# A change to a kernel

A Trainium2 kernel in raw Bass. Each change is traced through the code before it is run; then its result is given, and at the end why.

## The inputs

From the reference program:

~~~python
D_MODEL = 2048
BATCH = 1
SEQ = 256
DEPTH = 2
HEAD_DIM = 128
ATTN_WIDTH = D_MODEL // 2
N_Q_HEADS = ATTN_WIDTH // HEAD_DIM
N_KV_HEADS = max(1, N_Q_HEADS // 4)
GQA_GROUP = N_Q_HEADS // N_KV_HEADS
KV_WIDTH = N_KV_HEADS * HEAD_DIM
WINDOW = 128
BLOCK = 128
GMLP_WIDTH = D_MODEL - ATTN_WIDTH
GMLP_HEAD_DIM = 128
N_GMLP_HEADS = GMLP_WIDTH // GMLP_HEAD_DIM
CHUNK = 128
IN_WIDTH = ATTN_WIDTH + 2 * KV_WIDTH + 2 * GMLP_WIDTH
D_FF = 5632
CONV_WIDTH = 3
ROPE_THETA = 10000.0
EPS = 1e-6
MASK_VALUE = -1e30
DEPTH_2 = 1
CTX_LEN = 256
GRID_W = 64
N_MOD = 6
D_MIX = D_MODEL
HY_W = D_MIX // 2
HY_GROUPS = 8
HY_ORDER = 2
HY_PROJ = (HY_ORDER + 1) * HY_W
HY_CONV = 3
HY_POS_EMB = 33
HY_FILT_H = 64
HY_TARGET = 1e-2
HY_FAST = 0.3
HY_SLOW = 1.5
SSD_W = D_MIX - HY_W
SSD_HEADDIM = 64
SSD_HEADS = SSD_W // SSD_HEADDIM
SSD_GROUPS = 2
SSD_HPG = SSD_HEADS // SSD_GROUPS
SSD_STATE = 128
SSD_CONV = 3
SSD_CHUNK = 128
SSD_XBC = SSD_W + 2 * SSD_GROUPS * SSD_STATE
def setup_inputs(seed=0):
    out = dict(first_inputs(seed))
    for name, value in second_inputs(seed + 1).items():
        if name != "x":
            out[name + "_2"] = value
    return out
def setup_inputs(seed=0):
    import zlib
    import numpy as np
    out = dict(_drawn_inputs(seed))
    spreads = {}
    factors = {'norm1_g': 3.058,
     'q_norm_g': 8.0,
     'k_norm_g': 8.0,
     'sink': 8.0,
     'sgu_ln_g': 8.0,
     'sgu_ln_b': 8.0,
     'b_s': 7.067,
     'attn_out_g': 5.664,
     'sgu_out_g': 5.943,
     'norm2_g': 5.311,
     'conv_b': 8.0,
     'ctx_2': 6.403,
     'c_ctx_2': 8.0,
     'norm1_w_2': 11.172,
     'hy_conv_b_2': 37.171,
     'filt_freq_2': 2.672,
     'hy_norm_w_2': 56.856,
     'ssd_conv_b_2': 64.0,
     'ssd_d_2': 64.0,
     'ssd_norm_w_2': 56.0,
     'norm2_w_2': 11.215}
    for name, (base, spread) in spreads.items():
        noise = np.random.default_rng([zlib.crc32(name.encode()), seed]).standard_normal(out[name].shape)
        drawn = base * np.exp(spread * noise) if base else spread * noise
        out[name] = jnp.asarray(drawn.astype(out[name].dtype))
    for name, factor in factors.items():
        out[name] = (out[name] * factor).astype(out[name].dtype)
    return out
~~~

## The kernel

This version passes the check below. Parts that the changes do not touch are left out, as marked.

~~~python
import math
import numpy as np
D, TOK, TT, P = 2048, 256, 2, 128
KT = D // P
CH = 512
NS = 4
HD, NQ, NKV = 128, 8, 2
DFF = 5632
FT = DFF // P
NPAIR = DFF // CH
EPS = 1e-6
HYW = SSW = 1024
HY_EMB, HY_HID = 33, 64
NH, PH = 16, 64
# ... lines 15 to 46 left out
def program(nc, t, out):
# ... lines 48 to 54 left out
    def sb(name, shape, dtype=F32, at=None):
        size = 4 * int(np.prod(shape[1:]))
        if at is None:
            at = base[0]
            base[0] = at + (size + 31) // 32 * 32
        return nc.alloc_sbuf_tensor_at(name, shape, dtype, offset=at), at
    def sbt(name, shape, dtype=F32, at=None):
        return sb(name, shape, dtype, at)[0]
    x_sb = sbt("x_sb", [P, TT, D])
    raw, lo, hi, at_raw, at_hi = [], [], [], [], []
# ... lines 65 to 72 left out
    ident = sbt("ident_sb", [P, P])
# ... lines 74 to 98 left out
    scale2 = sbt("scale2", [P, 3, KT])
    c_parts, c_ss, c_rstd = sbt("c_parts", [P, TT, 4]), st("c_ss", TT), st("c_rstd", TT)
    dt_b = sbt("dt_b", [P, 32], at=at_band + 1280)
    a_log = sbt("a_log", [P, 32], at=at_band + 1408)
    d_res = sbt("d_res", [P, NH], at=at_band + 1792)
    filt = sbt("filt", [HY_HID, 3])
    not_first = st("not_first_sb", 1)
# ... lines 106 to 111 stand in the diff
        nonlocal a
        r = sbt(name, shape, dtype, a)
        a += 4 * int(np.prod(shape[1:]))
# ... lines 115 to 178 left out
    hc_h = sbt("hc_h", [P, KT, TOK], F32R, at(64))
    hc_f = sbt("hc_f", [P, KT, TOK], at=at(48))
    hc_l = sbt("hc_l", [P, KT, TOK], F32R, at(48))
# ... lines 182 to 208 left out
    FC = 256
# ... lines 210 to 220 left out
    g_rows = [sbt(f"g_rows{i}", [P, D], at=at(104)) for i in range(2)]
    g_diags = [sbt(f"g_diag{i}", [P, 4, P], at=(at_junk2, at_sum0)[i]) for i in range(2)]
    g_diag = g_diags[0]
    hid_h = sbt("hid_h", [P, KT, TOK], F32R, at(32))
    hid_l = sbt("hid_l", [P, KT, TOK], F32R, at(48))
    n2_f = sbt("n2_f", [P, KT, TOK], at=at(32))
    y2 = [sbt(f"y2_{i}", [P, TT, CH], at=at(88 + 4 * i)) for i in range(2)]
    res_t = [sbt(f"res_t{i}", [P, TT, CH], at=at(80 + 4 * i)) for i in range(2)]
    f_norm = sbt("f_norm", [P, D], at=at(64))
    y_sum = [sbt(f"y_sum{i}", [P, TT, CH], at=at((96, 100, 72, 76)[i])) for i in range(4)]
# ... lines 231 to 236 left out
    ps = lambda n: nc.alloc_psum_tensor(n, [P, CH], F32)
    acc = [[ps(f"acc{p}{i}") for i in range(TT)] for p in range(2)]
    tb = [ps(f"turn{i}") for i in range(2)]
    side = [ps("side0"), ps("side1")]
    sem = nc.alloc_semaphore
    w_loaded = [[sem(f"w_loaded{s}_{h}") for h in range(2)] for s in range(NS)]
    w_hi = [[sem(f"w_hi{s}_{h}") for h in range(2)] for s in range(NS)]
    w_lo = [[sem(f"w_lo{s}_{h}") for h in range(2)] for s in range(NS)]
    w_free = [[sem(f"w_free{s}_{h}") for h in range(2)] for s in range(NS)]
    acc_free = [sem(f"acc_free{p}") for p in range(2)]
    t_full = [sem(f"t_full{b}") for b in range(2)]
    t_free = [sem(f"t_free{b}") for b in range(2)]
# ... lines 249 to 252 left out
    ctx_n, gate_full, gate_rows = sem("ctx_n"), sem("gate_full"), sem("gate_rows")
# ... lines 254 to 262 left out
    ada_post, ada_mod = sem("ada_post"), sem("ada_mod")
# ... lines 264 to 274 left out
    side_full = [sem(f"side_full{b}") for b in range(2)]
    side_free = [sem(f"side_free{b}") for b in range(2)]
    gate2_s, ssd_sq, mix_s = sem("gate2_s"), sem("ssd_sq"), sem("mix_s")
# ... lines 278 to 284 stand in the diff
    O_END = [max(n for n in range(16) if O_SEQ[n][0] == c) for c in range(4)]
    O_ORDER = [["p0", "p1", "p2", "p3", "p4", "p5", "p6", "a0", "p7", "p8", "p9", "p10", "p11", "a1", "p12", "p13", "p14", "p15"]]
    O_ADA = {5: (0, 0), 6: (0, 1), 10: (1, 0), 11: (1, 1)}
    UP_ORDER = ["p0", "p1", "p2", "a0", "p3", "p4", "p5", "p6", "a1", "p7"]
    def spread(after, first):
        order = []
        for n in range(11):
            order.append(f"p{n}")
            if n in after:
                order.append(f"a{first + after.index(n)}")
# ... lines 295 to 303 left out
    ADA_LAYER, ADA_SINGLE, ADA_UP = 9, 2, 4
# ... lines 305 to 307 left out
    PRODUCT_AT, ADA_AT, UP_AT, at_ = {}, {}, [], 0
# ... lines 309 to 332 left out
    UL = U_UP + 4 * NPAIR
    assert UL % 2 == 0
    ACC, counts = {}, [1, 1]
    for l in range(2):
        uses_ = [(("in", c), c + l, 1) for c in range(7)] + [(("o", c), c + 1 + l, 1) for c in range(4)]
# ... lines 338 to 351 left out
        count, last = {"in": (4, 7), "o": (16, 1), "dn": (DN, 4)}[stage]
# ... lines 353 to 382 left out
    DT = 3
    SHARED = 4
    FIRST = [0, 4, 8, 12] + [13 + 5 * c for c in range(8)]
    OUT0 = FIRST[-1] + 5
    OUT = [(0, 2), (0, 3), (1, 2), (1, 3), (0, 0), (0, 1), (1, 0), (1, 1)] + [(c, k) for c in (2, 3) for k in range(4)]
    OUT_FIRST = [min(n for n in range(16) if OUT[n][0] == c) for c in range(4)]
    OUT_LAST = [max(n for n in range(16) if OUT[n][0] == c) for c in range(4)]
# ... lines 390 to 401 left out
    def mlp_product(n):
        return mlp_at(f"p{n}") if n < 32 else MLP_L + mlp_at(f"p{n - 32}")
# ... lines 404 to 411 left out
    def ring(n, q=0):
        return n % NS, q * (MLP_L // NS) + (R2 + n // NS)
# ... lines 414 to 425 left out
    for n in list(range(3)) + list(HY_CH):
        streams = "xc" if n < 3 else "x"
# ... lines 428 to 438 left out
    MLP_U = UL + 2 + len(order) // 2
# ... lines 440 to 448 left out
    for z, pairs in enumerate(Z_PAIRS):
        for m, p in enumerate(pairs):
            if p < 2:
                uses[p].append(("Z", z, m))
    for c in range(4):
        uses[c % 2].append(("out", c))
    USES = {u: (p, counts[p] + i) for p in range(2) for i, u in enumerate(uses[p])}
    MLP_A = [counts[p] + len(uses[p]) for p in range(2)]
# ... lines 457 to 461 left out
        side_uses[b] += [("conv", o, c) for o in range(2) for c in range(2)]
        side_uses[b] += (["root"], [])[b]
    SIDE = [{u: k for k, u in enumerate(side_uses[b])} for b in range(2)]
# ... lines 465 to 470 stand in the diff
    def dt_view(w, h):
        return w[:, 2 * h, 0:256].rearrange("p (k n) -> p k n", n=32)
    def conv_buffers(n, s):
# ... lines 474 to 478 left out
    def table_rows(l):
        r0, pairs = 0, []
        for name, n in (("norm1_g", 16), ("norm2_g", 16), ("attn_out_g", 8), ("sgu_out_g", 8)):
            pairs.append((staged[r0:r0 + n, 0], layer_rows(name, l, n)))
            r0 += n
        pairs.append((staged[r0:r0 + 8, 0], t["b_s"][ds(l, 1)].rearrange("o h p -> (o h) p")))
        pairs.append((staged[0:88, 1], layer_rows("conv_b", l, 88)))
# ... lines 486 to 491 left out
    def _(sp):
        def piece(src, s, r, n=4):
            for h in range(2):
                ks = slice(2 * h, min(2 * h + 2, n))
                sp.wait_ge(w_free[s][h], r)
# ... lines 497 to 500 left out
        sp.dma_start(ident[:], t["ident"]).then_inc(ident_in, 16)
# ... lines 502 to 591 left out
        def filter_load(s):
            o, ch = s // 4, slice(s % 4 * FC, (s % 4 + 1) * FC)
            sp.wait_ge(flt_taps, s)
            w3 = t["filt_w3_2"][0].rearrange("k (o d n) -> k o d n", o=2, d=2)
            sp.dma_start(flt_w[:], w3[:, o, :, ch]).then_inc(flt_in, 16)
            sp.dma_start(flt_decay[:], t["decay"][:, :, ch]).then_inc(flt_in, 16)
            sp.dma_start(flt_b[s % 2][:], t["hy_bias_2"][:, o, ch].to_broadcast([P, FC])).then_inc(flt_in, 16)
# ... lines 599 to 610 left out
        for j, (col, _, _) in enumerate(CHUNKS):
            if j == DT:
                s, r = ring(FIRST[j])
                for h in range(2):
                    sp.wait_ge(w_free[s][h], r)
# ... lines 616 to 632 left out
        for n in (2, 3):
            for h in range(2):
                sp.wait_ge(w_free[ring(OUT0 + n)[0]][h], ring(OUT0 + n)[1])
# ... lines 636 to 660 left out
        for i in range(TT):
            for c in range(4):
                sp.wait_ge(final_s, 4 * i + c + 1)
# ... lines 664 to 691 left out
    def _(act_):
        def split_hi(s, r, n=4):
            for h in range(2):
                ks = slice(2 * h, min(2 * h + 2, n))
                act_.wait_ge(w_loaded[s][h], r * 16)
                nc.scalar.activation(hi[s][:, ks], raw[s][:, ks], ACT.Copy).then_inc(w_hi[s][h], 1)
# ... lines 698 to 707 left out
        def layer_tables(l):
            act_.wait_ge(t_full[0], unit(l, U_TAB)[1])
            nc.scalar.activation(table[:, 0:T_CB], tb[0][:, 0:T_CB], ACT.Copy)
            nc.scalar.activation(table[:, T_CB:T_CW], tb[0][:, P:P + 88], ACT.Copy).then_inc(t_free[0], 1)
            act_.wait_ge(t_full[1], unit(l, U_TAB)[1])
            nc.scalar.activation(table[:, T_CW:].rearrange("p (k f) -> p k f", k=3),
                                 tb[1][:, 0:3 * P].rearrange("p (k f) -> p k f", k=3)[:, :, 0:88], ACT.Copy).then_inc(t_free[1], 1)
# ... lines 715 to 729 left out
        def whole_hi(names, full, dst, kt0):
            for i, u in enumerate(names):
                b, k = UNITS[u]
                act_.wait_ge(t_free[b], k + 1)
                two = slice(kt0 + 2 * i, kt0 + 2 * i + 2)
# ... lines 735 to 769 left out
        for l in range(2):
# ... lines 771 to 787 left out
            for c in range(7):
# ... lines 789 to 835 left out
                sl, r = product_place(l, "in", c, 3)
# ... lines 837 to 839 left out
                for i in range(TT):
# ... lines 841 to 844 left out
                    elif c < 3:
                        nc.scalar.activation(qk[:, i, 4 * c - 4:4 * c].rearrange("p h d -> p (h d)"), src[:], ACT.Copy, scale=root).then_inc(acc_free[p], 1)
                    else:
                        dst = gv if c < 5 else gu
                        o = CH * ((c - 3) % 2)
                        nc.scalar.activation(dst[:, i, o:o + CH], src[:], ACT.Gelu_apprx_tanh, scale=root).then_inc(acc_free[p], 1)
# ... lines 851 to 878 left out
            def gate_values(sl, r):
                act_.wait_ge(w_free[sl][1], r + 1)
                for k in range(TT):
                    nc.scalar.activation(y[1][:, k], acc[l][k][:], ACT.Copy, scale=x_rstd[:, k:k + 1]).then_inc(acc_free[l], 1)
            def up_pair(j, before, off, rb, i, q0, total):
# ... lines 884 to 886 left out
                def product_done(n):
                    sl, r = up_place(off, rb, f"p{n}")
                    act_.wait_ge(w_free[sl][1], r + 1)
# ... lines 890 to 901 left out
                for k in range(TT):
                    nc.scalar.activation(y[0][:, k], acc[1 - l][k][:], ACT.Copy, scale=x_rstd[:, k:k + 1]).then_inc(acc_free[1 - l], 1)
# ... lines 904 to 912 left out
            def act_hi(i):
                ks = slice(4 * DN_KT[i], 4 * DN_KT[i] + 4)
                nc.scalar.activation(ah[:, ks], act[:, ks], ACT.Copy).then_inc(ah_s, 1)
# ... lines 916 to 944 left out
        def split_hi2(n, q=0):
            s, r = ring(n, q)
            for h in range(2):
                act_.wait_ge(w_loaded[s][h], r * 16)
                v = (lambda w: dt_view(w, h)) if n == FIRST[DT] else lambda w: w[:, 2 * h:2 * h + 2]
                nc.scalar.activation(v(hi[s]), v(raw[s]), ACT.Copy).then_inc(w_hi[s][h], 1)
# ... lines 951 to 964 left out
        def back2(n, s):
            for i in range(back_units((n, s))):
# ... lines 967 to 970 left out
                else:
                    nc.scalar.activation(conv_dest(n, s, i), tb[b][:], ACT.Silu if n < 3 else ACT.Copy).then_inc(t_free[b], 1)
        split_hi2(2)
        act_.wait_ge(rstd, 18)
        nc.scalar.activation(x_n[:, 0], x_sb[:, 0], ACT.Copy, scale=x_rstd[:, 0:1]).then_inc(xn_ready, 1)
        split_hi2(3)
        whole_features([("x", i) for i in range(8)], in_f, in_h)
        for j in range(12):
            for n, s in pieces_of(j):
# ... lines 980 to 1001 left out
                if (j, s) == (SHARED + 1, 1):
                    act_.wait_ge(side_full[0], SIDE[0]["cum"] + 1)
                    nc.scalar.activation(dt_cum[:].rearrange("p t h -> p (t h)"), side[0][:, 0:P], ACT.Exp).then_inc(side_free[0], 1)
                if j == SHARED + 2 and s % 2 == 1:
                    for g in range(2):
                        act_.wait_ge(side_full[g], SIDE[g]["state", s // 2] + 1)
                        nc.scalar.activation(states[:, s // 2, g * CH:(g + 1) * CH], side[g][:], ACT.Copy).then_inc(side_free[g], 1)
            sl, r = ring(pieces_of(j)[-1][0])
            if j == DT:
                p, _ = USES["in", DT, "c"]
                act_.wait_ge(dt_ctx_s, 1)
                nc.scalar.activation(dt_T[:, 1], acc[p][0][0:32, 0:TOK], ACT.Copy).then_inc(acc_free[p], 1)
                p, _ = USES["in", DT, "x"]
                act_.wait_ge(w_free[sl][1], r + 1)
                nc.scalar.activation(dt_T[:, 0], acc[p][0][0:32, 0:TOK], ACT.Copy).then_inc(acc_free[p], 1)
                continue
            act_.wait_ge(w_free[sl][1], r + 1)
            for st_ in ("xc" if j < SHARED else "x"):
                p, k = USES["in", j, st_]
                for i in range(TT):
# ... lines 1022 to 1024 left out
                    else:
                        cols = 256 if (j, st_) == (2, "c") else CH
                        a = nc.scalar.activation(conv_buffers(j, st_)[0][:, i, 0:cols], acc[p][i][:, 0:cols], ACT.Copy)
                a.then_inc(acc_free[p], 1)
# ... lines 1029 to 1044 left out
        for i in range(4):
            b, k = UNITS["g", i]
            act_.wait_ge(t_full[b], k)
            nc.scalar.activation(g_rows[0][:, i * CH:(i + 1) * CH], tb[b][:], ACT.Copy).then_inc(t_free[b], 1)
# ... lines 1049 to 1070 left out
        def scaled_chunk(c):
            for u in (2 * c, 2 * c + 1):
                b, k = UNITS["n2", u]
                act_.wait_ge(t_full[b], k)
                for f in range(2):
                    kt = 2 * u + f
                    a = nc.scalar.activation(n2_f[:, kt], tb[b][:, f * TOK:(f + 1) * TOK], ACT.Copy, scale=scale2[:, 2, kt:kt + 1])
                a.then_inc(t_free[b], 1)
        for n in range(16):
            if n >= 2:
                split_hi2(OUT0 + n + 2)
            if n in OUT_LAST:
                x_squares2(OUT_LAST.index(n) + 1, OUT_LAST.index(n))
            if n - 3 in OUT_LAST:
                scaled_chunk(OUT_LAST.index(n - 3))
        scaled_chunk(3)
        for i in range(8):
            act_.wait_ge(n2_s, i + 1)
            for kt in (2 * i, 2 * i + 1):
                a = nc.scalar.activation(in_h[:, kt], n2_f[:, kt], ACT.Identity, bias=mod[:, 48 + kt, 0:1])
# ... lines 1091 to 1097 stand in the diff
                    for h in range(2):
                        act_.wait_ge(w_loaded[s][h], r * 16)
                        nc.scalar.activation(hi[s][:, 2 * h:2 * h + 2], raw[s][:, 2 * h:2 * h + 2], ACT.Copy).then_inc(w_hi[s][h], 1)
# ... lines 1101 to 1115 stand in the diff
                    act_.wait_ge(ada_mod, q + ADA_GATE)
                    for f in range(4):
                        kt = q * 4 + (4 * ADA_GATE + f)
                        a = nc.scalar.activation(g_diag[:, f], ident[:], ACT.Copy, scale=mod[:, ds(kt, 1), 0])
                    a.then_inc(gdiag_s, 1)
                if n == MLP_ROWS:
                    act_.wait_ge(gate_full, q + 1)
                    nc.scalar.activation(g_rows[1][:, ds(q * CH, CH)], side[1][:], ACT.Copy).then_inc(gate_rows, 1)
# ... lines 1124 to 1127 left out
    def _(dve):
        def split_lo(s, r, n=4):
            for h in range(2):
                ks = slice(2 * h, min(2 * h + 2, n))
                dve.wait_ge(w_hi[s][h], r)
                nc.vector.tensor_tensor(lo[s][:, ks], raw[s][:, ks], hi[s][:, ks].bitcast(F32), ALU.subtract).then_inc(w_lo[s][h], 1)
# ... lines 1134 to 1150 left out
        def modulate(i, both):
            dve.wait_ge(ada_post, i + 1)
            if both:
                nc.vector.tensor_tensor(mod[:, ds(i * 4, 4)], side[0][:, 0:8].rearrange("p (f c) -> p f c", c=2),
                                        b_ada[:, ds(i * 4, 4)].unsqueeze(2).to_broadcast([P, 4, 2]), ALU.add).then_inc(ada_mod, 1)
            else:
                nc.vector.tensor_tensor(mod[:, ds(i * 4, 4), 0], side[0][:, 0:4], b_ada[:, ds(i * 4, 4)], ALU.add).then_inc(ada_mod, 1)
        def add_to_x(l, stage, c, n):
            p, _ = ACC[l, stage, c]
            s, r = product_place(l, stage, 0 if stage == "o" else c, n)
            dve.wait_ge(w_free[s][1], r + 1)
            for i in range(TT):
                at = x_sb[:, i, ds(c * CH, CH)]
                nc.vector.tensor_tensor(at, at, acc[p][i][:], ALU.add).then_inc(acc_free[p], 1)
        nc.vector.memset(cond_rows[:], 0.0).then_inc(first_clear, 1)
        nc.vector.memset(staged[:], 0.0).then_inc(staged_clear, 1)
        for s in range(NS):
            for h in range(2):
                dve.sem_inc(w_free[s][h], 1)
# ... lines 1170 to 1174 left out
        def whole(names, full, low, high, which, shift, kt0, done):
            def low_part(i):
                dve.wait_ge(part2_hi, done + i + 1)
                two = slice(kt0 + 2 * i, kt0 + 2 * i + 2)
                nc.vector.tensor_tensor(low[:, two], full[:, two], high[:, two].bitcast(F32), ALU.subtract).then_inc(part2_lo, 1)
# ... lines 1180 to 1207 left out
        def ada_half(s, r, q, half, vectors):
# ... lines 1209 to 1219 left out
            dve.drain().then_inc(w_lo[s][half], 1)
            dve.sem_inc(w_free[s][half], 1)
# ... lines 1222 to 1246 left out
        for l in range(2):
# ... lines 1248 to 1251 left out
            def evicted(c):
                p, count = ACC[l, "in", c]
                dve.wait_ge(acc_free[p], count + 2)
# ... lines 1255 to 1412 left out
            for n in range(16):
# ... lines 1414 to 1423 left out
                if n in (2, 3):
                    k0 = 8 + 4 * (n - 2)
# ... lines 1426 to 1585 left out
        def filter_taps(s):
            for b in range(2):
                dve.wait_ge(side_full[b], SIDE[b]["h", s] + 1)
            two = lambda b: side[b][:].rearrange("p (t n) -> p t n", t=TT)
            nc.vector.tensor_tensor(flt_h0[:], two(0), flt_decay[:], ALU.mult).then_inc(side_free[0], 1)
            nc.vector.scalar_tensor_tensor(flt_q[:, 0], two(1)[:, 0], not_first[:], flt_decay[:, 0], ALU.mult, ALU.mult)
            nc.vector.tensor_tensor(flt_q[:, 1], two(1)[:, 1], flt_decay[:, 1], ALU.mult).then_inc(side_free[1], 1)
# ... lines 1593 to 1627 left out
        for i in range(8):
# ... lines 1629 to 1631 left out
            two = slice(2 * i, 2 * i + 2)
            nc.vector.tensor_tensor(in_l[:, two], in_f[:, two], in_h[:, two].bitcast(F32), ALU.subtract).then_inc(part2_lo, 1)
        dve.sem_inc(mt_used, 2)
        def last_modulation(i):
            dve.wait_ge(side_full[0], SIDE[0]["ada", i] + 1)
            nc.vector.tensor_tensor(mod[:, 4 * i:4 * i + 4, 0], side[0][:, 0:4], b_ada[:, 4 * i:4 * i + 4], ALU.add).then_inc(side_free[0], 1)
        for j in range(12):
            for n, s in pieces_of(j):
                if n + 2 in ADA2:
                    i, q = ADA2[n + 2]
                    sl, r = ring(n + 2)
                    for h in range(2):
                        dve.wait_ge(w_loaded[sl][h], r * 16)
                        c_sums(ada_last[i - ADA_BLOCK], raw[sl][:, 2 * h:2 * h + 2], 4 * q + 2 * h, 2).then_inc(w_hi[sl][h], 1)
                        dve.drain().then_inc(w_lo[sl][h], 1)
                        dve.sem_inc(w_free[sl][h], 1)
# ... lines 1648 to 1659 left out
                if j == DT:
                    sl, r = ring(FIRST[DT])
                    dve.wait_ge(w_free[sl][1], r + 1)
# ... lines 1663 to 1718 left out
        for g in range(2):
            for i in range(TT):
                ch = slice(g * CH, (g + 1) * CH)
# ... lines 1722 to 1731 left out
            a.then_inc(acc_free[g], 1)
        dve.drain()
        nc.vector.tensor_tensor(xs[0][:], xs[0][:], zg[:], ALU.mult).then_inc(gate2_s, 1)
        def spectra(z):
            o, c = z // 2, z % 2
            ch = slice(c * CH, (c + 1) * CH)
            for m in range(2):
# ... lines 1739 to 1749 left out
                if Z_PAIRS[z][m] < 2:
                    a.then_inc(acc_free[Z_PAIRS[z][m]], 1)
# ... lines 1752 to 1755 left out
        def convolved(z):
            o, c = z // 2, z % 2
            ch = slice(c * CH, (c + 1) * CH)
            for i in range(TT):
                dve.wait_ge(side_full[i], SIDE[i]["conv", o, c] + 1)
                nc.vector.tensor_tensor(hy[0][:, i, ch], side[i][:], hy[1 + o][:, i, ch], ALU.mult).then_inc(side_free[i], 1)
# ... lines 1762 to 1786 left out
        split_lo2(OUT0 + 2)
# ... lines 1788 to 1793 left out
        nc.vector.tensor_scalar(ss2[:, 1], ss2[:, 1], 1.0 / P, EPS, ALU.mult, ALU.add).then_inc(stat, 1)
        dve.wait_ge(rstd, 20)
        z_groups = hy[0][:].rearrange("p t (g w) -> p (t g) w", w=P)
# ... lines 1797 to 1807 stand in the diff
            if n >= 2:
                split_lo2(OUT0 + n + 2)
            if n in OUT_LAST:
# ... lines 1811 to 1817 stand in the diff
            dve.wait_ge(part2_hi, 24 + i + 1)
            for kt in (2 * i, 2 * i + 1):
                a = nc.vector.scalar_tensor_tensor(in_l[:, kt], n2_f[:, kt], mod[:, 48 + kt, 0:1], in_h[:, kt].bitcast(F32), ALU.add, ALU.subtract)
            a.then_inc(part2_lo, 1)
        for u in (6, 7):
            b, k = UNITS["n2", u]
            dve.wait_ge(t_free[b], k + 1)
        dve.wait_ge(side_full[0], SIDE[0]["root"] + 1)
        for i in range(8):
            two = n2_f[:, 2 * i:2 * i + 2]
            nc.vector.tensor_tensor(two, two, side[0][:, 0:TOK].unsqueeze(1).to_broadcast([P, 2, TOK]), ALU.mult).then_inc(n2_s, 1)
            if i > 0:
                block_n2_low(i - 1)
# ... lines 1831 to 1837 stand in the diff
                    for h in range(2):
                        ks = slice(2 * h, 2 * h + 2)
                        dve.wait_ge(w_hi[s][h], r)
                        nc.vector.tensor_tensor(lo[s][:, ks], raw[s][:, ks], hi[s][:, ks].bitcast(F32), ALU.subtract).then_inc(w_lo[s][h], 1)
                if n % NS == 1 and 1 <= n // NS <= 4:
                    c = n // NS - 1
# ... lines 1844 to 1865 stand in the diff
                if n == MLP_MOD:
                    dve.wait_ge(ada_post, q + (2 * ADA_LAYER + 1))
                    kt = q * 4 + 4 * ADA_GATE
                    nc.vector.tensor_tensor(mod[:, ds(kt, 4), 0], side[0][:, 0:4], b_ada[:, ds(kt, 4)], ALU.add).then_inc(ada_mod, 1)
                if last and n in (17, 21, 25, 28):
                    c = (n - 17) // 4 if n < 28 else 3
                    ch = slice(c * CH, (c + 1) * CH)
                    dve.wait_ge(gate_rows, c + 2)
                    nc.vector.tensor_tensor(y_sum[c][:], y_sum[c][:], g_rows[1][:, ch].unsqueeze(1).to_broadcast([P, TT, CH]), ALU.mult)
                    dve.drain()
                    nc.vector.tensor_tensor(x_sb[:, :, ch], x_sb[:, :, ch], y_sum[c][:], ALU.add)
                    dve.drain()
        for c in range(4):
            nc.vector.memset(y_sum[c][:], 0.0)
# ... lines 1880 to 1884 left out
        for i in range(TT):
            for c in range(4):
                ch = slice(c * CH, (c + 1) * CH)
                nc.vector.scalar_tensor_tensor(x_sb[:, i, ch], x_sb[:, i, ch], x_rstd[:, i:i + 1], f_norm[:, ch], ALU.mult, ALU.mult).then_inc(final_s, 1)
    @block.tensor
    def _(pe):
        def product(p, s, r, high, low, k0, first, final):
            for k in range(4):
                kt = k0 + k
                if k % 2 == 0:
                    pe.wait_ge(w_lo[s][k // 2], r)
# ... lines 1896 to 1900 left out
                if k % 2 == 1:
                    last.then_inc(w_free[s][k // 2], 1)
        def ada_total(i, both):
            pe.wait_ge(ada_mod, i + 1)
# ... lines 1905 to 1923 left out
        def turn2(u, blocks, to=None):
# ... lines 1925 to 1944 left out
        for b in range(2):
            nc.tensor.transpose(tb[b][:, 0:P], cond_rows[:, b], ident[:]).then_inc(t_full[b], 1)
# ... lines 1947 to 1951 left out
        for l in range(2):
# ... lines 1953 to 1987 left out
            def take_acc(stage, c):
                p, count = ACC[l, stage, c]
                pe.wait_ge(acc_free[p], count)
                return p
            def added(stage, c):
                p, count = ACC[l, stage, c]
                pe.wait_ge(acc_free[p], count + 2)
# ... lines 1995 to 2000 left out
            for c in range(7):
                p = take_acc("in", c)
                for s in range(NS):
# ... lines 2004 to 2009 left out
                    if (l, c, s) == (1, 0, 0):
                        pq, count = ACC[0, "dn", 3]
                        pe.wait_ge(acc_free[pq], count + 2)
# ... lines 2013 to 2070 left out
            def turn_chunk(j, c):
                pe.wait_ge(acc_free[(vp, gp)[c]], j * 2 + ((v_reads, g_reads)[c] + 2))
# ... lines 2073 to 2079 left out
            def up_pair(j, before, off, rb, i, q0, total):
                def up_product(n):
                    product((vp, gp)[n // 4], *up_place(off, rb, f"p{n}"), n2_high, n2_low, 4 * (n % 4), 0, KT - 1)
                pe.wait_ge(acc_free[vp], j * 2 + v_reads)
# ... lines 2084 to 2095 left out
                pe.wait_ge(acc_free[gp], j * 2 + g_reads)
# ... lines 2097 to 2101 left out
            for c in range(4):
                p = take_acc("dn", c)
                for i in range(DN):
# ... lines 2105 to 2130 left out
                    if (c, i) in DN_TOTAL:
                        total = l * ADA_LAYER + DN_TOTAL[c, i]
# ... lines 2133 to 2135 left out
                        for u in (2 * (i - 6), 2 * (i - 6) + 1):
                            turn2(("ctx", u), [ctx_sb[:, j, kt * P:(kt + 1) * P] for kt in (2 * u, 2 * u + 1) for j in range(TT)])
        def product2(n, k0, streams, q=0, first=0, final=KT - 1, frees=True):
            s, r = ring(n, q)
# ... lines 2140 to 2163 stand in the diff
                        nc.tensor.matmul(o, wl[:, k], h_[:, kt], start=False, stop=False)
                        last = nc.tensor.matmul(o, wh[:, k], l_[:, kt], start=False, stop=(kt == KT - 1))
                    if done is not None and h == 1:
                        last.then_inc(done, 1)
                last.then_inc(w_free[s][h], 1)
        def turn_dt():
            for s in "xc":
                read(("in", DT, s))
            o = fill_side(1, "dt")
            for m in range(2):
                for i in range(TT):
                    at_ = 32 * (2 * m + i)
                    last = nc.tensor.transpose(o[:, at_:at_ + 32], dt_T[:, m, i * P:(i + 1) * P], ident[0:32, 0:32])
            last.then_inc(side_full[1], 1)
        def take(use):
            p, k = USES[use]
            pe.wait_ge(acc_free[p], k)
            return p
        def read(use):
            p, k = USES[use]
            pe.wait_ge(acc_free[p], k + 1)
        def emptied(u):
            b, k = UNITS[u]
            pe.wait_ge(t_free[b], k + 1)
# ... lines 2188 to 2210 left out
        def running_sums():
            o = fill_side(0, "cum")
            pe.wait_ge(da_s, 1)
            for m in range(2):
                near = ((LE, GE), (GT, LT))[m]
                for i in range(TT):
                    for d in range(2):
                        at_ = 64 * m + 32 * i + NH * d
# ... lines 2219 to 2231 left out
        def last_total(i):
            sl, r = ring(max(n for n in ADA2 if ADA2[n][0] == i))
            o = fill_side(0, ("ada", i))
            pe.wait_ge(w_free[sl][1], r + 1)
# ... lines 2236 to 2238 left out
        def filter_visit(slot):
            if slot in FLT_A:
                s = FLT_A.index(slot)
                if s == 0:
                    pe.wait_ge(ada_mod, 2 * ADA_LAYER + 1)
# ... lines 2244 to 2258 left out
                    for tt in range(TT):
                        last = nc.tensor.matmul(o[:, tt * FC:(tt + 1) * FC], fdft[:, m, tt], src[:, tt], start=True, stop=True)
                    last.then_inc(side_full[m], 1)
# ... lines 2262 to 2270 stand in the diff
                    product2(n, 4 * s, streams[1:], frees=False)
                    filter_visit(s - 4)
                    if s > 0:
                        turn_x2(2 * s - 2)
                        turn_x2(2 * s - 1)
            for n, s in pieces_of(j):
# ... lines 2277 to 2280 left out
                if j == DT:
                    product_dt(n, [(*streams[1][0:3], dt_ctx_s), (*streams[0][0:3], None)])
                    filter_visit(n)
                    continue
                product2(n, 4 * s, streams[0:1] if j == 0 else streams)
# ... lines 2286 to 2312 left out
        def head_sums(h, m):
            pe.wait_ge(dlh_s, h + 1)
            for d in range(2):
# ... lines 2316 to 2318 left out
                own = ((0, 0), (2 * P, P)) if d == 0 else ((P, 0), (2 * P, 2 * P))
# ... lines 2320 to 2322 left out
                part = 2 * P if d == 0 else P
# ... lines 2324 to 2404 left out
        def turn_added(c):
            pe.wait_ge(x_up, c + 1)
            for u in (2 * c, 2 * c + 1):
                turn2(("n2", u), [x_sb[:, j, kt * P:(kt + 1) * P] for kt in (2 * u, 2 * u + 1) for j in range(TT)])
        for n, (c, k) in enumerate(OUT):
            if n == 0:
                for i in (2, 3):
                    emptied(("ssd", i))
            if n in (NS, NS + 1):
                for i in (2 * (n - NS), 2 * (n - NS) + 1):
# ... lines 2415 to 2421 stand in the diff
                turn_added(OUT_LAST.index(n - 2))
        turn_added(3)
        o = fill_side(0, "root")
        pe.wait_ge(diag_s, 1)
        for i in range(TT):
# ... lines 2427 to 2463 stand in the diff
                            last = nc.tensor.matmul(side[0][:, f:f + 1], ada_sum[0][:, f * P:(f + 1) * P], one[:], start=True, stop=True)
                        last.then_inc(ada_post, 1)
                    if n == MLP_SPREAD:
                        pe.wait_ge(gate_rows, q + 1)
                        pe.wait_ge(gdiag_s, q + 5)
# ... lines 2469 to 2474 stand in the diff
    block_guard.__exit__(None, None, None)
def kernel(**inputs):
    import concourse.bacc as bacc
# ... lines 2478 to 2489 left out
~~~

## The check

Each version is built for the chip and then run in the instruction-level simulator with its race detector on. The run must end, and the outputs must be finite and agree with the reference within bounds. A version can fail by a data race, a semaphore race, a deadlock, NaN or inf, wrong values, a read of memory that it has not written, or a refusal by the build. The simulator fills memory that was never written with NaN and refuses most reads of bytes that still belong to an earlier tile.

## Change 1, to the kernel above

~~~diff
--- before.py
+++ after.py
@@ -106,6 +106,7 @@
     ss2, rstd2 = sbt("ss2", [P, 2, 16]), sbt("rstd2", [P, 2, 16])
     in_h, U = sb("in_h", [P, KT, TOK], F32R)
     in_l = sbt("in_l", [P, KT, TOK], F32R)
+    in_hl = sbt("in_hl", [P, 2, KT, TOK], F32R, U)
     KB = 1024
     a = U + 8 * KB
     def ar(name, shape, dtype=F32):
@@ -278,7 +279,8 @@
     sin_arg, sin_s, spec_s = sem("sin_arg"), sem("sin_s"), sem("spec_s")
     yf_s, conv_s, gdiag_s = sem("yf_s"), sem("conv_s"), sem("gdiag_s")
     n2_s = sem("n2_s")
-    hid_hi, hid_sq, final_s = sem("hid_hi"), sem("hid_sq"), sem("final_s")
+    hid_hi, hid_sq, hid_lo, final_s = sem("hid_hi"), sem("hid_sq"), sem("hid_lo"), sem("final_s")
+    hid_free, sum_free = [sem(f"hid_free{b}") for b in range(2)], [sem(f"sum_free{b}") for b in range(3)]
     IN_ORDER = [["p0", "p1", "p2", "p3"]] * 7
     O_SEQ = [(0, 0), (0, 1), (1, 0), (1, 1), (0, 2), (0, 3), (1, 2), (1, 3)] + [(c, k) for c in (2, 3) for k in range(4)]
     O_BEGIN = [min(n for n in range(16) if O_SEQ[n][0] == c) for c in range(4)]
@@ -465,6 +467,8 @@
     def z_banks(z, m):
         p = Z_PAIRS[z][m]
         return acc[p] if p < 2 else [tb[UNITS["z", z, i][0]] for i in range(TT)]
+    hid_banks = [[*tb, *side], [*acc[0], *acc[1]]]
+    sum_banks, SUM_AT = [tb, acc[0], acc[1]], [0, 1, 2, 1]
     w_in_b, w_out_b = t["w_in_2"][0], t["w_out_2"][0]
     w1_b, w2_b = t["w_mlp1_2"][0], t["w_mlp2_2"][0]
     V_N1, V_N2, V_HY, V_SSD, V_CB, V_CW = 0, 16, 32, 40, 48, 84
@@ -1091,7 +1095,6 @@
             a.then_inc(part2_hi, 1)
         def hidden(q, last):
             kq = q * 4 if last else act_.snap(q * 4)
-            xq = None if last else 0
             for n in range(32):
                 if not (last and n >= 30):
                     s, r = ring(mlp_product(n + 2), q)
@@ -1101,15 +1104,9 @@
                 if n % NS == 1 and 1 <= n // NS <= 4:
                     c = n // NS - 1
                     for u in range(2):
-                        act_.wait_ge(t_full[u], kq + (MLP_U + c))
-                        nc.scalar.activation(hid_h[:, 4 * c + 2 * u:4 * c + 2 * u + 2].rearrange("p k n -> p (k n)"), tb[u][:], ACT.Copy).then_inc(hid_hi, 1)
-                if n < 16 and n % NS == 3:
-                    p = n // NS % 2
-                    sl, r = ring(mlp_product(n), q)
-                    act_.wait_ge(w_free[sl][1], r + 1)
-                    for i in range(TT):
-                        a = nc.scalar.activation(y2[p][:, i], acc[p][i][:], ACT.Relu)
-                    a.then_inc(acc_free[p], 1)
+                        if u == 0:
+                            act_.wait_ge(hid_sq, kq + (c + 1))
+                        nc.scalar.activation(hid_h[:, 4 * c + 2 * u:4 * c + 2 * u + 2].rearrange("p k n -> p (k n)"), y2[c % 2][:, u], ACT.Copy).then_inc(hid_hi, 1)
                 if last and n >= 16 and n % NS == 3:
                     x_squares2(4 + (n - 16) // NS + 1, (n - 16) // NS)
                 if n == MLP_DIAG:
@@ -1797,11 +1794,11 @@
         nc.vector.tensor_tensor(z_groups, z_groups, rstd2[:, 1].unsqueeze(2).to_broadcast([P, 16, P]), ALU.mult).then_inc(mix_s, 1)
         split_lo2(OUT0 + 3)
         mix_low(1)
-        def gated_add(g, p, c):
+        def gated_add(g, p, c, banks, free):
             ch = slice(c * CH, (c + 1) * CH)
             for i in range(TT):
-                a = nc.vector.tensor_tensor(res_t[p][:, i], acc[p][i][:], g_rows[g][:, ch], ALU.mult)
-            a.then_inc(acc_free[p], 1)
+                a = nc.vector.tensor_tensor(res_t[p][:, i], banks[i][:], g_rows[g][:, ch], ALU.mult)
+            a.then_inc(free, 1)
             dve.drain()
             nc.vector.tensor_tensor(x_sb[:, :, ch], x_sb[:, :, ch], res_t[p][:], ALU.add).then_inc(x_up, 1)
         for n in range(16):
@@ -1811,7 +1808,7 @@
                 sl, r = ring(OUT0 + n)
                 dve.wait_ge(w_free[sl][1], r + 1)
                 c = OUT_LAST.index(n)
-                gated_add(0, c % 2, c)
+                gated_add(0, c % 2, c, acc[c % 2], acc_free[c % 2])
         x_norm(56, 21)
         diagonal(x_rstd)
         def block_n2_low(i):
@@ -1831,7 +1828,6 @@
         block_n2_low(7)
         def hidden(q, last):
             hq = 8 * q if last else dve.snap(q * 8)
-            aq = 4 * q if last else dve.snap(q * 4)
             for n in range(32):
                 if not (last and n >= 30):
                     s, r = ring(mlp_product(n + 2), q)
@@ -1844,22 +1840,31 @@
                     for u in range(2):
                         dve.wait_ge(hid_hi, hq + (2 * c + u + 1))
                         two = slice(4 * c + 2 * u, 4 * c + 2 * u + 2)
-                        nc.vector.tensor_tensor(hid_l[:, two].rearrange("p k n -> p (k n)"), tb[u][:],
-                                                hid_h[:, two].rearrange("p k n -> p (k n)").bitcast(F32), ALU.subtract).then_inc(t_free[u], 1)
+                        nc.vector.tensor_tensor(hid_l[:, two].rearrange("p k n -> p (k n)"), y2[c % 2][:, u],
+                                                hid_h[:, two].rearrange("p k n -> p (k n)").bitcast(F32), ALU.subtract).then_inc(hid_lo, 1)
                 if n % NS == 3:
                     c, p = n // NS % 4, n // NS % 2
+                    sl, r = ring(mlp_product(n), q)
+                    dve.wait_ge(w_free[sl][1], r + 1)
                     if n >= 16:
-                        sl, r = ring(mlp_product(n), q)
-                        dve.wait_ge(w_free[sl][1], r + 1)
+                        banks, free = sum_banks[SUM_AT[c]], sum_free[SUM_AT[c]]
                         if last:
-                            gated_add(1, p, c)
+                            gated_add(1, p, c, banks, free)
                         else:
                             for i in range(TT):
-                                a = nc.vector.tensor_tensor(y_sum[c][:, i], y_sum[c][:, i], acc[p][i][:], ALU.add)
-                            a.then_inc(acc_free[p], 1)
+                                a = nc.vector.tensor_tensor(y_sum[c][:, i], y_sum[c][:, i], banks[i][:], ALU.add)
+                            a.then_inc(free, 1)
                     else:
-                        dve.wait_ge(acc_free[p], aq + (MLP_A[p] + c // 2 + 1))
-                        nc.vector.tensor_tensor(y2[p][:], y2[p][:], y2[p][:], ALU.mult).then_inc(hid_sq, 1)
+                        for f in range(4):
+                            bank = hid_banks[p][f]
+                            nc.vector.tensor_copy(y2[p][:, f // 2, f % 2 * TOK:(f % 2 + 1) * TOK], bank[:, TOK:])
+                        dve.drain()
+                        for f in range(4):
+                            part = y2[p][:, f // 2, f % 2 * TOK:(f % 2 + 1) * TOK]
+                            a = nc.vector.tensor_tensor(part, part, hid_banks[p][f][:, 0:TOK], ALU.add)
+                        a.then_inc(hid_free[p], 1)
+                        dve.drain()
+                        nc.vector.scalar_tensor_tensor(y2[p][:], y2[p][:], 0.0, y2[p][:], ALU.max, ALU.mult).then_inc(hid_sq, 1)
                 if n in MLP_ADA:
                     k, h = MLP_ADA[n]
                     ada_half(*ring(mlp_at(f"a{k}"), q), k, h, 1)
@@ -2140,24 +2145,37 @@
             for h in range(2):
                 pe.wait_ge(w_lo[s][h], r)
                 wh, wl = hi[s][:, 2 * h:2 * h + 2], lo[s][:, 2 * h:2 * h + 2]
-                for p, h_, l_, cols in streams:
+                for banks, h_, l_, cols in streams:
                     for k in range(2):
                         kt = k0 + 2 * h + k
                         for i in range(TT):
                             tok = slice(i * P, (i + 1) * P)
-                            o = acc[p][i][:, 0:cols]
+                            o = banks[i][:, 0:cols]
                             nc.tensor.matmul(o, h_[:, kt, tok], wh[:, k, 0:cols], start=(kt == first), stop=False)
                             nc.tensor.matmul(o, h_[:, kt, tok], wl[:, k, 0:cols], start=False, stop=False)
                             last = nc.tensor.matmul(o, l_[:, kt, tok], wh[:, k, 0:cols], start=False, stop=(kt == final))
                 if frees:
+                    last.then_inc(w_free[s][h], 1)
+        def product_features(n, k0, banks, q):
+            s, r = ring(n, q)
+            for k in range(4):
+                kt, h = k0 + k, k // 2
+                if k % 2 == 0:
+                    pe.wait_ge(w_lo[s][h], r)
+                for f in range(4):
+                    cols = slice(f * P, (f + 1) * P)
+                    both = banks[f][:].rearrange("p (a n) -> p a n", a=2)
+                    nc.tensor.matmul(both, hi[s][:, k, cols], in_hl[:, :, kt], start=(kt == 0), stop=(kt == KT - 1))
+                    last = nc.tensor.matmul(banks[f][:, 0:TOK], lo[s][:, k, cols], in_hl[:, 0, kt], start=False, stop=(kt == KT - 1))
+                if k % 2 == 1:
                     last.then_inc(w_free[s][h], 1)
         def product_dt(n, streams):
             s, r = ring(n)
             for h in range(2):
                 pe.wait_ge(w_lo[s][h], r)
                 wh, wl = dt_view(hi[s], h), dt_view(lo[s], h)
-                for p, h_, l_, done in streams:
-                    o = acc[p][0][0:32, 0:TOK]
+                for banks, h_, l_, done in streams:
+                    o = banks[0][0:32, 0:TOK]
                     for k in range(KT // 2):
                         kt = KT // 2 * h + k
                         nc.tensor.matmul(o, wh[:, k], h_[:, kt], start=(kt == 0), stop=False)
@@ -2262,9 +2280,9 @@
         pe.wait_ge(dft_in, 48)
         for j in range(12):
             cols = CHUNKS[j][2]
-            streams = [(take(("in", j, "x")), in_h, in_l, 32 if j == DT else CH)]
+            streams = [(acc[take(("in", j, "x"))], in_h, in_l, 32 if j == DT else CH)]
             if j < SHARED:
-                streams.append((take(("in", j, "c")), hc_h, hc_l, cols))
+                streams.append((acc[take(("in", j, "c"))], hc_h, hc_l, cols))
             if j == 0:
                 for n, s in pieces_of(j):
                     pe.wait_ge(part2_lo, 2 * s + 2)
@@ -2415,7 +2433,7 @@
                     emptied(("hy", i))
             if n in OUT_FIRST:
                 p = take(("out", c))
-            product2(OUT0 + n, 4 * k, [(c % 2, in_h, in_l, CH)], 0, 4 * OUT[OUT_FIRST[c]][1], 4 * OUT[OUT_LAST[c]][1] + 3)
+            product2(OUT0 + n, 4 * k, [(acc[c % 2], in_h, in_l, CH)], 0, 4 * OUT[OUT_FIRST[c]][1], 4 * OUT[OUT_LAST[c]][1] + 3)
             if n in (1, 2):
                 turn_branch(1, (2 * n - 2, 2 * n - 1))
             if n - 2 in OUT_LAST:
@@ -2427,37 +2445,33 @@
             last = nc.tensor.matmul(o[:, i * P:(i + 1) * P], masks[:, ONES], diag[:, i], start=True, stop=True)
         last.then_inc(side_full[0], 1)
         def hidden(q, last_q):
-            aq = 4 * q if last_q else pe.snap(q * 4)
-            def turn_hidden(c):
-                p = c % 2
-                pe.wait_ge(hid_sq, aq + (c + 1))
-                for u in range(2):
-                    pe.wait_ge(t_free[u], aq + (MLP_U + c))
-                    for f in range(2 * u, 2 * u + 2):
-                        for i in range(TT):
-                            at_ = (f % 2) * TOK + i * P
-                            last = nc.tensor.transpose(tb[u][:, at_:at_ + P], y2[p][:, i, f * P:(f + 1) * P], ident[:])
-                    last.then_inc(t_full[u], 1)
+            hq = 8 * q if last_q else pe.snap(q * 8)
             for c in range(4):
-                p = c % 2
-                pe.wait_ge(acc_free[p], aq + (MLP_A[p] + c // 2))
+                for uses_ in (2 * q + c // 2,) if last_q else (pe.snap(q * 2 + c // 2),):
+                    if c < 2 and not last_q:
+                        uses_ = pe.snap(q * 2)
+                    pe.wait_ge(hid_free[c % 2], uses_)
+                if c == 0:
+                    pe.wait_ge(sum_free[0], q)
+                    pe.wait_ge(ada_mod, q + (2 * ADA_LAYER + 1))
+                    pe.wait_ge(gate_rows, q + 1)
+                if c == 1:
+                    pe.wait_ge(sum_free[1], 2 * q if last_q else pe.snap(q * 2))
+                    pe.wait_ge(sum_free[2], q)
                 for s in range(NS):
                     if c == 0:
                         pe.wait_ge(part2_lo, 16 + 2 * s + 2)
-                    product2(mlp_product(NS * c + s), 4 * s, [(p, in_h, in_l, CH)], q)
-                    if s == 0 and c > 0:
-                        turn_hidden(c - 1)
+                    product_features(mlp_product(NS * c + s), 4 * s, hid_banks[c % 2], q)
             for c in range(4):
-                p = c % 2
-                pe.wait_ge(acc_free[p], aq + (MLP_A[p] + 2 + c // 2))
+                if c < 2:
+                    pe.wait_ge(hid_free[c], (2 * q + 2) if last_q else pe.snap(q * 2 + 2))
+                if c == 3:
+                    pe.wait_ge(sum_free[1], (2 * q + 1) if last_q else pe.snap(q * 2 + 1))
                 for s in range(NS):
                     if c == 0:
-                        for u in range(2):
-                            pe.wait_ge(t_free[u], aq + (MLP_U + s + 1))
+                        pe.wait_ge(hid_lo, hq + 2 * (s + 1))
                     n = 16 + NS * c + s
-                    product2(mlp_product(n), 4 * s, [(p, hid_h, hid_l, CH)], q)
-                    if (c, s) == (0, 0):
-                        turn_hidden(3)
+                    product2(mlp_product(n), 4 * s, [(sum_banks[SUM_AT[c]], hid_h, hid_l, CH)], q)
                     if n == MLP_TOTAL:
                         pe.wait_ge(ada_sums, q + (2 * ADA_LAYER + 1))
                         for f in range(4):
@@ -2469,6 +2483,10 @@
                         for f in range(4):
                             last = nc.tensor.matmul(side[1][:, f * P:(f + 1) * P], masks[:, ONES], g_diag[:, f], start=True, stop=True)
                         last.then_inc(gate_full, 1)
+        for p in range(2):
+            pe.wait_ge(acc_free[p], MLP_A[p])
+        for u in (6, 7):
+            emptied(("n2", u))
         with pe.Fori(0, 3) as q:
             hidden(q, False)
         hidden(3, True)
~~~

### Trace

1. Hunks in order.
- SBUF: `in_hl`, [P, 2, KT, TOK] F32R, is laid at `U`, over `in_h` and `in_l`.
- Semaphores: `hid_lo`, `hid_free[2]` and `sum_free[3]` are new.
- Banks: `hid_banks` = [tb0, tb1, side0, side1] and the four `acc` banks. `sum_banks` = tb, acc[0], acc[1], with `SUM_AT` = 0, 1, 2, 1.
- ACT `hidden`: the Relu eviction of `acc` goes, and `hid_h` is now copied from `y2` after `hid_sq`.
- DVE: `gated_add` takes banks and a semaphore. `hid_l` comes from `y2` and increments `hid_lo`. The eviction of the hidden banks moves to DVE.
- PE: `product2` and `product_dt` take banks. `product_features` is new, `turn_hidden` goes, `hidden` gets new waits, and four waits precede the `Fori`.

2. Layout of `in_hl`. One token plane is 16·256·4 = 16384 bytes, a multiple of 32, so `in_l` starts at U + 16384, which is plane 1 of `in_hl`. The view reads exactly the bytes written under the names `in_h` and `in_l`. `sb` with `at` given leaves `base` alone, so nothing moves.

3. Shapes and arithmetic of `product_features`. The first matmul has stationary [128, 128], moving [128, 2, 256] and output [128, 2, 256], which is 512 fp32, one bank. `start=(kt == 0)` covers all 512 columns; the `lo` matmul then adds into columns 0 to 255. DVE copies the right half into `y2`, drains, and adds the left half, so each instruction has one PSUM input. The sum is hi·h + lo·h + hi·l, the same three terms as before. `scalar_tensor_tensor(y2, 0.0, y2, max, mult)` gives max(v,0)·v, the squared Relu. Bank f holds feature tile f by token, and `y2[c % 2][:, u]` holds tiles 2u and 2u+1, matching `hid_h[:, 4c+2u : 4c+2u+2]`. The values are right.

4. Counters on ACT and DVE. `hid_sq` rises 4 per q and ACT waits for 4q + c + 1. `hid_hi` rises 8 per q and DVE waits for 8q + 2c + u + 1. `hid_lo` rises 8 per q and PE waits for 8q + 2(s+1). For q = 0, c = 0: DVE squares at n = 3, ACT copies at n = 5, DVE subtracts at n = 5, and PE needs `hid_lo` ≥ 2 at n = 16. For c = 3: squared at n = 15, split at n = 17, needed at product 19. DVE and ACT reach n = 17 once product 15 is done, and product 19's own split sits at n = 17 as well, so no cycle forms.

5. Can `y2` be overwritten early? Buffer 0 is written at n = 3 and next at n = 11. DVE itself passed `hid_hi` for chunk 0 at n = 5, and its explicit drains at n = 7 complete its subtraction before n = 11. In the next q, n = 3 follows n = 17. Could `hid_h` be overwritten while PE still reads it for the previous q? ACT writes it after `hid_sq`, which follows `w_free` of a product issued after all earlier sums; the Trainium skill's TensorE page says matmuls complete in program order. That closes it.

6. Bank reuse within the loop. At trip q, hidden c = 0 waits `hid_free[0]` ≥ 2q, and c = 2 waits 2q + 1. Sum c = 0 waits 2q + 2, met by DVE at n = 11; sum c = 1 waits `hid_free[1]` ≥ 2q + 2, met at n = 15. Sum c = 3 waits `sum_free[1]` ≥ 2q + 1, the c = 1 read. In the next trip `sum_free` must reach q+1, 2q+2 and q+1, and each is incremented exactly that often. For `side[0]` and `side[1]` after the total and the spread, `ada_mod` ≥ q + 19 and `gate_rows` ≥ q + 1 cover the previous trip's reads.

7. Entry, q = 0. The `acc` banks: `acc_free[p]` ≥ `MLP_A[p]` covers `gated_add(0, ...)`. The `tb` banks: `emptied(("n2", 6))` and `emptied(("n2", 7))` cover the ACT reads. Who last reads `side[0]`? PE fills it with `fill_side(0, "root")`, and DVE then reads it eight times:
`nc.vector.tensor_tensor(two, two, side[0][:, 0:TOK]...to_broadcast(...), ALU.mult).then_inc(n2_s, 1)`, with `block_n2_low(i - 1)` after each i > 0. These reads increment only `n2_s`, and PE has no printed wait on `n2_s` in this stretch.

8. Which PE wait could stand between those reads and the first write to `side[0]`? For c = 0 at q = 0 the waits are `hid_free[0]` ≥ 0, `sum_free[0]` ≥ 0, `ada_mod` ≥ 19, `gate_rows` ≥ 1 and `part2_lo` ≥ 16 + 2.
- `ada_mod` 19 was already required in `filter_visit` (`2 * ADA_LAYER + 1`), long before.
- `part2_lo`: s = 3 asks for 24 and `block_n2_low` supplies eight, so the base is 16. Value 18 therefore arrives when `block_n2_low(1)` ends. The DVE queue is mult 0, mult 1, low 0, mult 2, low 1, mult 3, low 2, and so on to mult 7. At 18, mults 3 to 7 still lie ahead.
- `w_lo` for products 0 and 1: `hidden` only splits `mlp_product(n + 2)`. The two earlier ones come from `split_lo2(OUT0 + n + 2)` at n = 14 and 15, before the root reads, so this holds nothing back.
- `gate_rows` ≥ 1: its first increment is in left-out lines. The printed wait shows nothing that ties it to the root reads; PE asked for the same value only to guard `side[1]`.

9. Following it through: PE passes `part2_lo` 18 and issues f = 0 and f = 1 into `tb`. Then f = 2, kt = 0 writes all of `side[0]` with `start=True`, while DVE runs mults 3 to 7 from `side[0][:, 0:TOK]`. Before the change, c = 0 went to `acc[0]`, so `side[0]` was not touched until `MLP_TOTAL`. The PSUM page says a TensorE write and a VectorE read of one bank and quadrant at once is a collision. Here nothing orders the write after the reads, and mults 3 to 7 would also multiply by overwritten values.

10. Remaining places. `side[1]` at entry: its last listed uses belong to the convolutions, whose reads on DVE precede the mix, `gated_add` and `block_n2_low`, so `part2_lo` 18 orders them. `hid_h` over `n2_f`: ACT's write follows `hid_sq`, which DVE issues after `block_n2_low(7)`. `product_dt` and its callers pass `acc[...]` lists consistently.

11. Weighing. Shapes, values and loop counters hold. The one fault is at the first trip: the root row in `side[0]` is overwritten by hidden chunk 0 while five DVE reads of it are unordered with the write. The forecast is a data race on that PSUM bank, met before any wrong output could be compared. The residual doubt is the unprinted first increment of `gate_rows`.

Verdict before the run: it fails with a data race (chance of passing: 10 in 100).

### Result

The version read memory that it had not written, or went out of bounds.

~~~text
RuntimeError: Attempt to read data for sbuf tensor in_hl_106 (id: 63) accessed memory that's potentially conflicting with
  - in_h_104 (line 60, 
~~~

## Trying a fix

The message names a read through `in_hl_106` (id 63) of bytes that conflict with `in_h_104`; line 60 belongs to `in_h_104`, and the text is cut there. Change 1 allocates `in_hl` at `U` as a third tensor. `in_h` fills U to U + 16384 and `in_l` the next 16384 bytes, and every printed write uses those two names. `product_features` reads both planes under a name that never wrote them. The repair must give writers and readers one owner. One `in_hl` allocation with `in_h` and `in_l` as its planes keeps the 512-column moving operand, which two separate matmuls would give up. Steps 7 to 9 also hold: the root reads of `side[0]` end with `n2_s` at 8, so PE must wait for that before hidden chunk 0.

~~~diff
--- before.py
+++ after.py
@@ -105,7 +105,6 @@
     not_first = st("not_first_sb", 1)
     ss2, rstd2 = sbt("ss2", [P, 2, 16]), sbt("rstd2", [P, 2, 16])
-    in_h, U = sb("in_h", [P, KT, TOK], F32R)
-    in_l = sbt("in_l", [P, KT, TOK], F32R)
-    in_hl = sbt("in_hl", [P, 2, KT, TOK], F32R, U)
+    in_hl, U = sb("in_hl", [P, 2, KT, TOK], F32R)
+    in_h, in_l = in_hl[:, 0], in_hl[:, 1]
     KB = 1024
     a = U + 8 * KB
@@ -2488,4 +2487,5 @@
         for u in (6, 7):
             emptied(("n2", u))
+        pe.wait_ge(n2_s, 8)
         with pe.Fori(0, 3) as q:
             hidden(q, False)
~~~

Writes and reads of both planes now belong to `in_hl`. The space stays 32768 bytes and `U` is unchanged. The eight root multiplications need nothing from PE's `hidden`, so the wait for 8 makes no cycle. The risks are a left-out use of `in_h` or `in_l` that needs a tensor rather than a slice, and a further ordering fault that the early stop concealed. Both seem less likely than a pass. Chance of passing: 76 in 100.

The patched version stopped with an error in the simulator.

~~~text
RuntimeError: I-20680: start=False matmul into turn0 outside an open accumulation group in that PSUM bank (none started, already stopped, or the data belongs to another group): missing start=True?
~~~

### A second try, on top of the first

The run shows the first fault gone: `in_hl` is no longer refused, and a fault that it hid now shows. The message names a `start=False` matmul into `turn0`, which is `tb[0]`, outside an open accumulation group. In `product_features` both matmuls carry `stop=(kt == KT - 1)`. At kt = 15, f = 0, the wide matmul into `both` therefore stops the group in that bank, and the `lo` matmul into columns 0 to 255 follows with `start=False`. `product2` avoids this by stopping only on its final term. The repair must put the only stop on the last matmul of each bank. The wide one can carry it, and then from kt = 1 the narrow term goes first. At kt = 0 the wide one must still start.

~~~diff
--- before.py
+++ after.py
@@ -2165,6 +2165,9 @@
                     cols = slice(f * P, (f + 1) * P)
                     both = banks[f][:].rearrange("p (a n) -> p a n", a=2)
-                    nc.tensor.matmul(both, hi[s][:, k, cols], in_hl[:, :, kt], start=(kt == 0), stop=(kt == KT - 1))
-                    last = nc.tensor.matmul(banks[f][:, 0:TOK], lo[s][:, k, cols], in_hl[:, 0, kt], start=False, stop=(kt == KT - 1))
+                    for wide in ((True, False) if kt == 0 else (False, True)):
+                        if wide:
+                            last = nc.tensor.matmul(both, hi[s][:, k, cols], in_hl[:, :, kt], start=(kt == 0), stop=(kt == KT - 1))
+                        else:
+                            last = nc.tensor.matmul(banks[f][:, 0:TOK], lo[s][:, k, cols], in_hl[:, 0, kt], start=False, stop=False)
                 if k % 2 == 1:
                     last.then_inc(w_free[s][h], 1)
~~~

Each hidden bank now gets one start and one stop, both on the matmul that spans it, with every narrow term between them. The three terms of the sum are unchanged, and `last` is still the final matmul before `w_free`. What remains is that the narrow term at kt = 0 must be accepted as part of the wider group, and that values and races past this point have not yet been checked. Chance of passing: 77 in 100.

The patched version passed the check.

The patched version passed, though it was not run on a chip. The runs confirm that one owner for both planes ends the refusal and that the new order of `stop` satisfies the group check. The last patch only quiets that check, since it keeps the same three terms. Moving the narrow term first is needed only at kt = 15. A `stop` on the narrow matmul alone is another place, untried. `pe.wait_ge(n2_s, 8)` holds chunk 0 until all root reads end. No run tested it alone, and "PE must wait for that" rests on left-out lines about `gate_rows`.

## Why change 1 failed

Two rules decide the case. The first comes from the check's wording: most reads are refused when their bytes belong to another tensor. Before the change, PE read `in_h` and `in_l` under the names that wrote them. On a chip this read alone would return the intended bytes, since the Trainium skill's SBUF page describes an operand as a start address with steps and counts. Only the checker objects to it.

The second comes from the second run: the simulator's group check wants a group that is still open in its bank for a matmul with `start=False`, so under that check no matmul of a group may follow its `stop`. Before the change, the hidden products went through `product2`, which sets `stop` on the last of its three terms alone. `product_features` set it on both matmuls of the last kt. On a chip the late term would still have been added, because the skill's PSUM page gives the flag for the last matmul no observable effect. The new order changes in which sequence the terms are added, not which terms.

The trace in hindsight. Step 2 went wrong. It computed the overlap correctly, then concluded "The view reads exactly the bytes written under the names `in_h` and `in_l`". `in_hl` is no view there but a third allocation, and asking which printed line writes under that name would have given the answer.

Step 3 checked `start` but not `stop`, which the failing version sets on both matmuls of the last kt; the second run stopped on that. Step 11 is false for both reasons: "The one fault is at the first trip" leaves out two refusals, and neither run stopped on the forecast data race.

Steps 7 to 9 name a further fault, PE writing `side[0]` while DVE mults 3 to 7 read the root row. The printed lines support the missing order, but the first increment of `gate_rows` is left out. The patched version adds the wait on `n2_s` from the first try on, so no run shows whether the race was real.

To carry over. When a second tensor is allocated at the offset of existing ones to serve as a combined view, check which name each byte is written under: this simulator refuses most reads through another allocation, while slices of one allocation are accepted. When matmuls of different widths share a bank, check `stop` as well as `start`: under this simulator's group check no further `start=False` matmul of the group may follow the one that stops it.
